# A change to a kernel

A Trainium2 kernel in raw Bass. Each change is traced through the code before it is run; then its result is given, and at the end why.

## The inputs

From the reference program:

~~~python
D_MODEL = 1024
BATCH = 1
SEQ = 512
DEPTH = 2
D_MIX = D_MODEL
RET_HEADS = 8
RET_DK = 64
RET_DV = 64
RET_CHUNK = 128
ROPE_BASE = 10000.0
NSA_HEADS = 8
NSA_KV_HEADS = 2
NSA_GROUP = NSA_HEADS // NSA_KV_HEADS
NSA_DH = 64
CMP_BLOCK = 32
CMP_STRIDE = 16
CMP_HIDDEN = 4 * NSA_DH
SLC_BLOCK = 64
SLC_TOPN = 16
WINDOW = 512
Q_BLOCK = 128
D_FF = 2816
CONV_WIDTH = 3
RMS_EPS = 1e-6
SEL_FORCE = 1e3
NEG_INF = -1e30
IN_SPLITS = (RET_HEADS * RET_DK, RET_HEADS * RET_DK, RET_HEADS * RET_DV, RET_HEADS * RET_DV, NSA_HEADS * NSA_DH, 6 * NSA_KV_HEADS * NSA_DH, 3 * NSA_HEADS)
IN_COLS = 2 * RET_HEADS * RET_DK + 2 * RET_HEADS * RET_DV + NSA_HEADS * NSA_DH + 6 * NSA_KV_HEADS * NSA_DH + 3 * NSA_HEADS
kernel_name = 'hybrid_retnet_nsa_convffn_sandwich'
_drawn_inputs = setup_inputs
def setup_inputs(seed: int = 0) -> dict:
    key = jax.random.key(seed)
    ks = jax.random.split(key, 24)
    nrm = lambda k, shape, s: jax.random.normal(k, shape, jnp.float32) * s
    gain = lambda k: 1.0 + 0.05 * jax.random.normal(k, (DEPTH, D_MODEL), jnp.float32)
    L = CMP_BLOCK * NSA_DH
    return {
        'x': nrm(ks[0], (BATCH, SEQ, D_MODEL), 1.0),
        'ln_mix_pre': gain(ks[1]),
        'ln_mix_post': gain(ks[2]),
        'ln_ffn_pre': gain(ks[3]),
        'ln_ffn_post': gain(ks[4]),
        'w_in': nrm(ks[5], (DEPTH, D_MODEL, IN_COLS), D_MODEL ** -0.5),
        'w_out': nrm(ks[6], (DEPTH, D_MIX, D_MODEL), D_MIX ** -0.5),
        'cmp_k_pos': nrm(ks[7], (DEPTH, CMP_BLOCK, NSA_DH), 0.1),
        'cmp_k_w1': nrm(ks[8], (DEPTH, L, CMP_HIDDEN), L ** -0.5),
        'cmp_k_b1': nrm(ks[9], (DEPTH, CMP_HIDDEN), 0.01),
        'cmp_k_w2': nrm(ks[10], (DEPTH, CMP_HIDDEN, NSA_DH), CMP_HIDDEN ** -0.5),
        'cmp_k_b2': nrm(ks[11], (DEPTH, NSA_DH), 0.01),
        'cmp_v_pos': nrm(ks[12], (DEPTH, CMP_BLOCK, NSA_DH), 0.1),
        'cmp_v_w1': nrm(ks[13], (DEPTH, L, CMP_HIDDEN), L ** -0.5),
        'cmp_v_b1': nrm(ks[14], (DEPTH, CMP_HIDDEN), 0.01),
        'cmp_v_w2': nrm(ks[15], (DEPTH, CMP_HIDDEN, NSA_DH), CMP_HIDDEN ** -0.5),
        'cmp_v_b2': nrm(ks[16], (DEPTH, NSA_DH), 0.01),
        'ffn_w_up': nrm(ks[17], (DEPTH, D_MODEL, 2 * D_FF), D_MODEL ** -0.5),
        'ffn_conv_w': nrm(ks[18], (DEPTH, CONV_WIDTH, 2 * D_FF), CONV_WIDTH ** -0.5),
        'ffn_conv_b': nrm(ks[19], (DEPTH, 2 * D_FF), 0.01),
        'ffn_w_down': nrm(ks[20], (DEPTH, D_FF, D_MODEL), D_FF ** -0.5),
    }
def setup_inputs(seed=0):
    import zlib
    import numpy as np
    out = dict(_drawn_inputs(seed))
    spreads = {}
    factors = {'cmp_k_pos': 6.716,
     'cmp_k_b1': 64.0,
     'cmp_k_b2': 64.0,
     'cmp_v_b1': 8.0,
     'cmp_v_b2': 4.471,
     'ffn_conv_b': 4.197}
    for name, (base, spread) in spreads.items():
        noise = np.random.default_rng([zlib.crc32(name.encode()), seed]).standard_normal(out[name].shape)
        drawn = base * np.exp(spread * noise) if base else spread * noise
        out[name] = jnp.asarray(drawn.astype(out[name].dtype))
    for name, factor in factors.items():
        out[name] = (out[name] * factor).astype(out[name].dtype)
    return out
~~~

## The kernel

This version passes the check below. Parts that the changes do not touch are left out, as marked.

~~~python
from contextlib import ExitStack
import numpy as np
import concourse.bass as bass
from concourse import mybir
F32 = mybir.dt.float32
F32R = mybir.dt.float32r
BF16 = mybir.dt.bfloat16
ACT = mybir.ActivationFunctionType
ALU = mybir.AluOpType
AXX = mybir.AxisListType.X
P = 128
DEPTH, SEQ, D = 2, 512, 1024
T = SEQ // P
KD = D // P
RH, DK = 8, 64
NH, NKV, DH = 8, 2, 64
# ... lines 17 to 19 left out
NCP = 32
HID = 4 * DH
FF = 2816
KF = FF // P
# ... lines 24 to 27 left out
EB = 3
CW = 1024
RING = 4
C_T = 0
# ... lines 32 to 38 left out
C_WO = C_F2 + 6
C_UP = C_WO + 8
C_DN = C_UP + 2 * KF
NCH = C_DN + KF
# ... lines 43 to 64 left out
def build(nc, x_in, wstream, gains, pars, b2v_in, consts, x_out):
    ctx = ExitStack()
    with ctx:
        def sb(name, shape, dt=F32, stack=ctx):
            return stack.enter_context(nc.sbuf_tensor(name, shape, dt))
        sems = {}
        def sem(name, per_layer, start=0):
            s = ctx.enter_context(nc.semaphore(name))
            sems[name] = (s, per_layer, start)
            return s
        def upto(s, layer, count):
            per, start = next((n, f) for q, n, f in sems.values() if q is s)
            assert count + start > 0, s
            return layer * per + (count + start)
# ... lines 79 to 83 left out
        act_hi = sb("act_hi", [P, KD, SEQ], F32R)
        act_lo = sb("act_lo", [P, KD, SEQ], F32R)
        raw = sb("raw", [P, RING, CW])
        w_hi = sb("w_hi", [P, RING, CW], F32R)
        w_lo = sb("w_lo", [P, RING, CW], F32R)
        g_mix_pre = sb("g_mix_pre", [P, D])
        g_rest = sb("g_rest", [P, 3, D])
# ... lines 91 to 99 stand in the diff
        head_ms = sb("head_ms", [P, RH])
        s_max = sb("s_max", [P, EB, G])
        s_bias = sb("s_bias", [P, EB, G])
# ... lines 103 to 106 left out
        VS = sb("VS", [P, T, 2 * NKV, 2 * DH], F32R)
# ... lines 108 to 112 left out
        with ExitStack() as ret:
# ... lines 114 to 127 left out
            with ExitStack() as early:
                h = sb("h", [P, 2, D], F32, early)
                mix = sb("mix", [P, D], F32, early)
# ... lines 131 to 135 left out
        with ExitStack() as att:
# ... lines 137 to 139 left out
            KL = sb("KL", [P, 2 * NKV, SEQ], F32R, att)
# ... lines 141 to 148 left out
        bank = ctx.enter_context(nc.psum_tensor("bank", [P, 8, 512], F32))
# ... lines 150 to 163 left out
        w_used = sem("w_used", NCH, start=RING)
        const_loaded = sem("const_loaded", 0)
        const_cast = sem("const_cast", 0)
# ... lines 167 to 179 stand in the diff
        th_ready = sem("th_ready", 4)
        sg_ready = sem("sg_ready", 4)
        vg_act = sem("vg_act", 8)
# ... lines 183 to 207 left out
        y_step = sem("y_step", 8)
# ... lines 209 to 233 left out
        wo_done = sem("wo_done", 6)
# ... lines 235 to 237 left out
        g_ready = sem("g_ready", KF, start=1)
        gh = sem("gh", KF)
        gl = sem("gl", KF)
        dn_done = sem("dn_done", T - 1)
        stored = sem("stored", 0)
        Y_BANK = (4, 5, 2, 3)
        UNITS = [(i, g, b) for i in range(T) for g in range(NKV) for b in range(2)]
        ITEMS = []
        UNIT_ITEMS = []
# ... lines 247 to 253 left out
        FIRST_OF_V = {v: min(k for k, it in enumerate(ITEMS) if it[1] == v) for v in range(T * NKV)}
        LAST_OF_V = {v: max(k for k, it in enumerate(ITEMS) if it[1] == v) for v in range(T * NKV)}
        last_turn = lambda n: max(k for k, it in enumerate(ITEMS) if it[0] == n)
        SCORES_AT = {}
        for n in range(2, NU):
            for p in range(2):
                before = UNIT_ITEMS[n - 2]
                SCORES_AT[n, p] = max([before[0] + p * (len(before) // 2)]
                                      + [SCORES_AT[q] + 1 for q in ((n - 1, p),) if q in SCORES_AT])
                assert SCORES_AT[n, p] + 2 <= UNIT_ITEMS[n][0]
# ... lines 264 to 276 stand in the diff
        def chunk_used(eng, layer, c):
            eng.wait_ge(w_used, layer * NCH + (c + 1 + RING))
        def tile_done(eng, layer, done, block_no, t, last_chunk):
            if t < T - 1:
                eng.wait_ge(done, upto(done, layer, (T - 1) * block_no + t + 1))
            else:
                chunk_used(eng, layer, last_chunk)
        block = ctx.enter_context(nc.Block())
        @block.sync
        def _(sp):
# ... lines 287 to 289 left out
            sp.dma_start(g_mix_pre[:], gains[0, 0:1, 0:D].broadcast_to([P, D])).then_inc(mixpre_loaded, 16)
# ... lines 291 to 322 left out
        def _(pool):
            pool.sem_inc(lo_ready, RING)
            pool.sem_inc(rstd_step, 1)
            nc.gpsimd.memset(minus_half[:], -0.5).then_inc(half_set, 1)
            nc.gpsimd.memset(eps1[:], EPS).then_inc(half_set, 1)
            nc.gpsimd.memset(eps4[:], 4.0 * EPS).then_inc(half_set, 1)
            pool.wait_ge(half_set, 3)
            def split_lo(layer, c):
                s = c % RING
                pool.wait_ge(hi_ready, upto(hi_ready, layer, c + 1))
                slot_free(pool, w_used, layer, c)
                nc.gpsimd.tensor_tensor(w_lo[:, s, :], raw[:, s, :], r32(w_hi[:, s, :]), ALU.subtract)\
                    .then_inc(lo_ready, 1)
            def split_lo_quad(layer, quad):
                for s in range(RING):
                    pool.wait_ge(hi_ready, layer * NCH + quad * RING + (s + 1))
# ... lines 339 to 367 stand in the diff
                for c in range(C_F0, C_F2 + 4):
                    split_lo(l, c)
# ... lines 370 to 381 stand in the diff
                    i = UNITS[n][0]
                    pool.wait_ge(r_step, upto(r_step, l, 6 * n + 3 * p + 3))
                    for r in (2 * p, 2 * p + 1):
                        e = E[:, n % EB, r, 0:P * (i + 1)]
                        nc.gpsimd.tensor_tensor(e, e, s_rec[:, n % EB, r:r + 1].broadcast_to([P, P * (i + 1)]),
                                                ALU.mult).then_inc(p_scaled, 1)
                def out_rest(v):
                    i, g = v // NKV, v % NKV
                    dst = (slice(None), slice(4 + 2 * g, 6 + 2 * g), slice(i * P, (i + 1) * P))
                    pool.wait_ge(oh_done, upto(oh_done, l, v + 1))
                    nc.gpsimd.tensor_tensor(act_lo[dst], o_f[:], r32(act_hi[dst]), ALU.subtract).then_inc(ol_done, 1)
# ... lines 393 to 395 left out
                for n in range(NU):
                    for k in UNIT_ITEMS[n]:
                        if k - 3 in LAST_OF_V.values():
                            out_rest(ITEMS[k - 3][1])
# ... lines 400 to 422 stand in the diff
                s = c % RING
                act.wait_ge(raw_loaded[s], upto(raw_loaded[s], layer, 16 * (c // RING + 1)))
                slot_free(act, w_used, layer, c)
                nc.scalar.activation(w_hi[:, s, :], raw[:, s, :], ACT.Copy).then_inc(hi_ready, 1)
            def hi_quad(layer, quad, s):
# ... lines 428 to 456 stand in the diff
                act_halves(l, T - 1, T - 1)
                for blk in range(5):
                    for c in range(4 * blk + 4, 4 * blk + 8):
                        hi(l, c)
                    if blk == 2:
                        for t in range(T):
                            tile_done(act, l, t_done, 2, t, 11)
                            nc.scalar.activation(rv[:, t, :], bank[:, 4 + t, :], ACT.Copy).then_inc(rv_ready, 1)
                    if blk == 3:
# ... lines 466 to 550 left out
                def exps(n, p):
# ... lines 552 to 556 left out
                    for r in (2 * p, 2 * p + 1):
                        nc.scalar.activation(E[:, n % EB, r, 0:P * (i + 1)], bank[:, r, 0:P * (i + 1)],
                                             ACT.Exp, bias=s_bias[:, n % EB, r:r + 1], scale=SM,
                                             accum_out=s_sum[:, n % EB, r:r + 1]).then_inc(e_done, 1)
                def p_round(k):
                    rows = NCP if ITEMS[k][0] is None else P
# ... lines 563 to 582 left out
                for n in range(NU):
                    for k in UNIT_ITEMS[n]:
# ... lines 585 to 587 left out
                        if k - 2 in LAST_OF_V.values():
                            out_first(ITEMS[k - 2][1])
                        if k - 3 in LAST_OF_V.values():
# ... lines 591 to 607 stand in the diff
                    act.wait_ge(w_used, l * NCH + it * RING + (C_UP + 2 * p + s + 1 + RING))
                    act.wait_ge(g_ready, l * KF + it * 2 + 1)
                    col = it * 2 + (s * KF + p)
                    w2 = par[:, Q_CV:Q_CV + 8 * KF].rearrange("p (n q) -> p n q", q=4)
                    nc.scalar.activation(cv[:, p, s, :], bank[:, 2 * p + s, :], ACT.Identity,
                                         bias=w2[:, bass.ds(col, 1), 3], scale=w2[:, bass.ds(col, 1), 2])\
                        .then_inc(cv0, 1)
                def gelu(it, p):
                    act.wait_ge(cv_step, l * (4 * KF) + it * 8 + (4 * p + 2 + AHEAD))
                    nc.scalar.activation(cv[:, p, 0, :], cv[:, p, 0, :], ACT.Gelu_apprx_tanh)\
                        .then_inc(gelu_done, 1)
                with act.Fori(0, KF // 2) as it:
                    for p in range(2):
                        for s in range(2):
                            conv_first(it, p, s)
                            hi_quad(l, it + (C_UP // RING + 1), 2 * p + s)
                        gelu(it, p)
                for k in range(KF):
                    if k >= KD:
                        act.wait_ge(w_used, upto(w_used, l, C_DN + k - KD + 1))
                    else:
                        act.wait_ge(w_used, upto(w_used, l, C_DN))
                    act.wait_ge(g_ready, upto(g_ready, l, k + 1))
                    nc.scalar.activation(act_hi[:, k % KD, :], gff[:, k, :], ACT.Copy).then_inc(gh, 1)
                    if C_DN + k + RING - 3 < NCH and k >= 3:
# ... lines 633 to 650 stand in the diff
                    dve.wait_ge(act_h, upto(act_h, layer, 2 * n + k2 + 1))
# ... lines 652 to 678 stand in the diff
                def rotate(m, dst, t, b):
                    at = 16 * m + 4 * t
                    src = bank[:, b, :].rearrange("p (h a f) -> p h a f", h=RH, a=2)
                    tmp = rtmp[:].rearrange("p (h a f) -> p h a f", h=RH, a=2)
                    wide = lambda tab: tab[:, t, :].unsqueeze(1).broadcast_to([P, RH, DK // 2])
                    tile_done(dve, l, t_done, m, t, 4 * m + 3)
                    nc.vector.tensor_tensor(
                        dst[:, t, :].rearrange("p (h f) -> p h f", f=DK // 2),
                        bank[:, b, :].rearrange("p (h f) -> p h f", f=DK // 2),
                        cos[:, t, :].unsqueeze(1).broadcast_to([P, 2 * RH, DK // 2]), ALU.mult)\
                        .then_inc(rot_step, 1)
                    dve.wait_ge(rot_step, upto(rot_step, l, at))
                    nc.vector.tensor_tensor(tmp[:, :, 0, :], src[:, :, 1, :], wide(nsin), ALU.mult)\
                        .then_inc(rot_step, 1)
# ... lines 693 to 733 left out
                def states(n):
# ... lines 735 to 744 left out
                    nc.vector.tensor_tensor(kvt[:], kv, bd, ALU.mult).then_inc(state_step, 1)
                    dve.wait_ge(ro_done, upto(ro_done, l, n + 1))
                    nc.vector.tensor_tensor(state[:], state[:], decay.unsqueeze(2).broadcast_to([P, 4, P]),
                                            ALU.mult).then_inc(state_step, 1)
                    dve.wait_ge(state_step, upto(state_step, l, at + 2))
                    nc.vector.tensor_tensor(state[:], state[:], kvt[:], ALU.add).then_inc(state_step, 1)
                def head_norms(n):
                    dve.wait_ge(osq_ready, upto(osq_ready, l, n + 1))
                    if n:
                        dve.wait_ge(rstd_step, upto(rstd_step, l, RS_RET(n - 1) + 1))
                    nc.vector.reduce_sum(head_ms[:], osq[:].rearrange("p (h e) -> p h e", h=RH), AXX)\
                        .then_inc(head_sum, 1)
                def outputs(n):
# ... lines 758 to 764 stand in the diff
                def z_build(s):
                    if s == 0:
                        nc.vector.memset(zf[:, :, :, NC:NCP], 0.0).then_inc(z_step, 1)
# ... lines 768 to 770 left out
                    for half in range(2):
                        rows = slice(half * DH, (half + 1) * DH)
                        for g in range(NKV):
                            src = bank[g * DH:(g + 1) * DH, s, :].rearrange("p (c m a) -> p m a c", m=8, a=2)
                            for m8 in range(2):
                                pos = par[rows, Q_POS + 16 * s + 8 * m8:Q_POS + 16 * s + 8 * m8 + 8]
                                nc.vector.tensor_tensor(
                                    zf[rows, 8 * m8:8 * m8 + 8, g, 0:NC], src[:, :, half, m8:m8 + NC],
                                    pos.unsqueeze(2).broadcast_to([DH, 8, NC]), ALU.add).then_inc(z_step, 1)
# ... lines 780 to 810 left out
                for f in range(2):
                    for g in range(NKV):
                        for half in range(2):
                            if g + half == 0:
                                dve.wait_ge(k_h, upto(k_h, l, 4 * (f + 1)))
                            rows = slice(half * DH, (half + 1) * DH)
# ... lines 817 to 855 left out
                def p_rest(k):
                    rows = NCP if ITEMS[k][0] is None else P
# ... lines 858 to 887 left out
                for a in range(2):
                    last = nc.vector.tensor_tensor(
# ... lines 890 to 906 left out
                nc.vector.tensor_tensor(cE[:], cE[:], c_rec[:].unsqueeze(2).broadcast_to([P, NR, NCP]),
                                        ALU.mult).then_inc(c_step, 1)
                for n in range(NU):
                    for k in UNIT_ITEMS[n]:
                        for unit, p in pairs_at(k - 2):
                            factors(unit, p)
                        p_rest(k)
                        for unit, p in pairs_at(k):
                            maxima(unit, p)
# ... lines 916 to 935 stand in the diff
                    for p in range(2):
                        for s in range(2):
                            col = it * 2 + (s * KF + p)
                            y = cv[:, p, s, :]
                            u = bank[:, 2 * p + s, :]
                            dve.wait_ge(cv0, l * (2 * KF) + it * 4 + (2 * p + s + 1))
                            nc.vector.scalar_tensor_tensor(
                                out=y[:, 1:SEQ], in0=u[:, 0:SEQ - 1], scalar=taps[:, bass.ds(col, 1), 1],
                                in1=y[:, 1:SEQ], op0=ALU.mult, op1=ALU.add).then_inc(cv_step, 1)
                            dve.wait_ge(cv_step, l * (4 * KF) + it * 8 + (4 * p + 2 * s + 1 + AHEAD))
                            nc.vector.scalar_tensor_tensor(
                                out=y[:, 2:SEQ], in0=u[:, 0:SEQ - 2], scalar=taps[:, bass.ds(col, 1), 0],
                                in1=y[:, 2:SEQ], op0=ALU.mult, op1=ALU.add).then_inc(cv_step, 1)
                        dve.wait_ge(cv_step, l * (4 * KF) + it * 8 + (4 * p + 4 + AHEAD))
                        dve.wait_ge(gelu_done, l * KF + it * 2 + (p + 1))
                        nc.vector.tensor_tensor(gff[:, bass.ds(it * 2 + p, 1), :].rearrange("p a c -> p (a c)"),
                                                cv[:, p, 0, :], cv[:, p, 1, :], ALU.mult).then_inc(g_ready, 1)
                for k in range(KF):
# ... lines 954 to 962 stand in the diff
            def arrived(layer, c):
                pe.wait_ge(lo_ready, upto(lo_ready, layer, c + 1))
            def passes(a, b):
                return ((a[0], b[0]), (a[0], b[1]), (a[1], b[0]))
            def turn_h(layer, n, t):
                pe.wait_ge(h_ready, upto(h_ready, layer, n + 1))
                for k in range(KD):
# ... lines 970 to 994 stand in the diff
                for k in range(KD):
                    cols = slice(k * P, (k + 1) * P)
                    for n, (a, v) in enumerate(passes((w_hi[:, s, cols], w_lo[:, s, cols]),
                                                      (act_hi[:, k, :], act_lo[:, k, :]))):
                        last = mm(bank[:, b, :], a, v, start=(k == 0 and n == 0), stop=(k == KD - 1 and n == 2))
                last.then_inc(w_used, 1)
            pe.sem_inc(w_used, RING)
# ... lines 1002 to 1010 stand in the diff
                            pe.wait_ge(act_l, upto(act_l, l, 2 * t + 2))
                        if blk == 1:
                            pe.wait_ge(act_l, upto(act_l, l, 8))
                        if blk == 2:
                            pe.wait_ge(rot_step, upto(rot_step, l, 4 * t + 3))
                        if blk == 3:
                            pe.wait_ge(rot_step, upto(rot_step, l, 16 + 4 * t + 3))
# ... lines 1018 to 1024 stand in the diff
                    pe.wait_ge(sg_ready, upto(sg_ready, l, 4))
                    if n:
                        pe.wait_ge(qk_copied, upto(qk_copied, l, 2 * n))
                        pe.wait_ge(qx_ready, upto(qx_ready, l, n))
                    else:
                        pe.wait_ge(rot_step, upto(rot_step, l, 32))
                    for m, src in ((0, qr), (1, kr)):
                        for a in range(4):
                            last = nc.tensor.transpose(bank[:, 2 + m, a * P:(a + 1) * P],
                                                       src[:, n, a * P:(a + 1) * P], ident)
                        last.then_inc(qk_turned, 1)
                def scores(n):
# ... lines 1037 to 1041 left out
                    for hd in range(RH):
                        rows = slice((hd % 2) * DK, (hd % 2 + 1) * DK)
                        last = mm(bank[:, 4 + hd % 2, (hd // 2) * P:(hd // 2 + 1) * P],
# ... lines 1045 to 1047 left out
                def ret_out(n):
                    if n:
                        pe.wait_ge(state_step, upto(state_step, l, 3 * n - 2))
                    if n < T - 1:
                        pe.wait_ge(vz_ready, upto(vz_ready, l, n + 1))
                        for a in range(4):
                            last = mm(bank[:, 7, a * P:(a + 1) * P], kr[:, n, a * P:(a + 1) * P],
# ... lines 1055 to 1061 left out
                    for a in range(4):
# ... lines 1063 to 1065 left out
                        for m in range(2):
                            hd = 2 * a + m
                            last = mm(bank[:, 6, hd * DK:(hd + 1) * DK], stm[:, hd, :],
# ... lines 1069 to 1071 left out
                def first_layer(s, c):
# ... lines 1073 to 1080 left out
                    for m in range(2):
                        for kk in range(4):
                            k = 4 * j + kk
                            cols = slice(kk * HID + m * P, kk * HID + (m + 1) * P)
# ... lines 1085 to 1150 left out
                def pair_scores(n, p):
# ... lines 1152 to 1158 left out
                    for r in (2 * p, 2 * p + 1):
# ... lines 1160 to 1164 left out
                        last = mm(dst, q, KL[:, 2 * b + g, 0:P * (i + 1)], start=False, stop=True,
                                  skip_group_check=True)
                    last.then_inc(s_done, 1)
                def turn_p(k):
# ... lines 1169 to 1173 left out
                    if n is None:
                        pe.wait_ge(c_step, upto(c_step, l, 9))
                        for r in range(G):
                            last = nc.tensor.transpose(bank[0:NCP, 4 + k % 2, r * P:(r + 1) * P],
                                                       cE[:, v * G + r, :], ident)
                    else:
                        for r in range(G):
                            if j == 0:
                                pe.wait_ge(p_scaled, upto(p_scaled, l, G * n + r + 1))
                            last = nc.tensor.transpose(bank[:, 4 + k % 2, r * P:(r + 1) * P],
                                                       E[:, n % EB, r, j * P:(j + 1) * P], ident)
                    last.then_inc(pt_done, 1)
                def product(k):
                    n, v, j = ITEMS[k]
                    first = k == FIRST_OF_V[v]
# ... lines 1189 to 1194 left out
                    if n is None:
                        pe.wait_ge(vc_l, upto(vc_l, l, 1))
                        g = v % NKV
                        w, rows = VcS[:, g, :], NCP
                    else:
                        i, g, b = UNITS[n]
                        w, rows = VS[:, j, 2 * b + g, :], P
# ... lines 1202 to 1217 left out
                for half in range(2):
                    def before(t, half=half):
                        if half == 0 and t == 0:
# ... lines 1221 to 1228 stand in the diff
                    for s in range(RING):
                        pe.wait_ge(act_l, upto(act_l, l, 16))
                        pe.wait_ge(lo_ready, l * NCH + it * RING + (C_UP + s + 1 + RING))
                        pe.wait_ge(cv_step, l * (4 * KF) + it * 8 + (2 * s + 2))
                        for k in range(KD):
                            cols = slice(k * P, (k + 1) * P)
                            for n, (a, v) in enumerate(passes((w_hi[:, s, cols], w_lo[:, s, cols]),
                                                              (act_hi[:, k, :], act_lo[:, k, :]))):
                                last = mm(bank[:, s, :], a, v, start=(k == 0 and n == 0),
# ... lines 1238 to 1257 stand in the diff
    inv = f(1.0) / f(10000.0) ** np.linspace(0.0, 1.0, DK // 2, dtype=f)
    ang = (np.arange(SEQ, dtype=f)[:, None] * inv[None, :]).astype(f)
    tab = lambda a: a.astype(f).reshape(T, P, DK // 2).transpose(1, 0, 2).reshape(P, -1)
    out[:, O_COS:O_SIN], out[:, O_SIN:O_NSIN], out[:, O_NSIN:O_DM] = tab(np.cos(ang)), tab(np.sin(ang)), tab(-np.sin(ang))
    log_g = np.log(f(1.0) - f(2.0) ** (f(-5.0) - np.arange(RH, dtype=f))).astype(f)
    i = np.arange(P, dtype=f)
    diff = i[None, :] - i[:, None]
    scale = f(DK ** -0.5)
# ... lines 1266 to 1279 left out
def _stream(w_in, w_out, kw1, vw1, w_up, w_down):
# ... lines 1281 to 1290 left out
    col = lambda s: w_in[:, :, kv + s * NKV * DH:kv + (s + 1) * NKV * DH]
# ... lines 1292 to 1300 left out
    for half in range(2):
# ... lines 1302 to 1345 left out
~~~

## The check

Each version is built for the chip and then run in the instruction-level simulator with its race detector on. The run must end, and the outputs must be finite and agree with the reference within bounds. A version can fail by a data race, a semaphore race, a deadlock, NaN or inf, wrong values, a read of memory that it has not written, or a refusal by the build. The simulator fills memory that was never written with NaN and refuses most reads of bytes that still belong to an earlier tile. The race detector takes semaphore waits and drains, with what follows from them, as order. Queue order serves between TensorE's matmuls and transposes, except in the row-tile case below; on another engine it does not order a compute instruction's write after an earlier compute instruction's read, whatever the distance. It also counts as data races, when nothing orders them, two engines on one PSUM bank and 32-partition quadrant, reads included; two matmuls from different row tiles of one tiling mode into one bank and quadrant; and two Pool instructions in which different Q7 cores both read or both write the same 16 partitions, the cores being counted from each operand's start partition. A wait on an engine's compute instruction covers its earlier compute instructions. Most reads of SBUF or PSUM bytes last written under another tensor's name are refused, padding included.

## Change 1, to the kernel above

~~~diff
--- before.py
+++ after.py
@@ -91,9 +91,12 @@
         par = sb("par", [P, NPAR])
         b2v = sb("b2v", [NCP, DH])
         gate = sb("gate", [P, T, 3 * NH])
-        sq_sum = sb("sq_sum", [P, 2])
-        mean_eps = sb("mean_eps", [P, RH])
-        rstd = sb("rstd", [P, RH])
+        sq_sum = sb("sq_sum", [P, 24])
+        mean = sb("mean", [P, 4 * T])
+        mean_eps = sb("mean_eps", [P, 4 * T])
+        rstd = sb("rstd", [P, 4 * T])
+        head_eps = sb("head_eps", [P, RH])
+        head_rstd = sb("head_rstd", [P, RH])
         minus_half = sb("minus_half", [P, RH])
         eps1 = sb("eps1", [P, 1])
         eps4 = sb("eps4", [P, RH])
@@ -167,13 +170,13 @@
         half_set = sem("half_set", 0)
         mixpre_loaded = sem("mixpre_loaded", 16)
         par_loaded = sem("par_loaded", 48)
-        sq_done = sem("sq_done", 24)
+        sq_done = sem("sq_done", 24, start=1)
         rstd_step = sem("rstd_step", 48, start=1)
         h_ready = sem("h_ready", 8, start=1)
         h_turned = sem("h_turned", 8)
         act_h = sem("act_h", 16)
         act_l = sem("act_l", 16)
-        x_step = sem("x_step", 24, start=1)
+        x_step = sem("x_step", 24, start=13)
         t_done = sem("t_done", 15)
         rot_step = sem("rot_step", 32, start=1)
         rv_ready = sem("rv_ready", 4)
@@ -264,13 +267,14 @@
         pairs_at = lambda k: [q for q, at in SCORES_AT.items() if at == k]
         RS_PRE1 = lambda t: 2 * t
         RS_RET = lambda n: 8 + 2 * n
-        RS_POST1 = lambda t: 16 + 5 * t
-        RS_PRE2 = lambda t: 19 + 5 * t
         RS_POST2 = lambda t: 36 + 3 * t
         SQ_PRE1 = lambda t: t
-        SQ_POST1 = lambda t: 4 + 3 * t
-        SQ_PRE2 = lambda t: 6 + 3 * t
         SQ_POST2 = lambda t: 16 + 2 * t
+        MID_NORMS = [("post", 0), ("post", 1), ("pre", 0), ("post", 2), ("pre", 1), ("post", 3), ("pre", 2), ("pre", 3)]
+        RS_MID, SQ_MID, rs, sq = {}, {}, 16, 4
+        for what in MID_NORMS:
+            RS_MID[what], SQ_MID[what] = rs, sq
+            rs, sq = (rs + 3, sq + 2) if what[0] == "post" else (rs + 2, sq + 1)
         def slot_free(eng, s, layer, c):
             before = c - RING if c >= RING else max(range(c, NCH, RING)) - NCH
             eng.wait_ge(s, layer * NCH + (before + 1 + RING))
@@ -339,29 +343,24 @@
                     pool.wait_ge(w_used, layer * NCH + quad * RING + (s + 1))
                     nc.gpsimd.tensor_tensor(w_lo[:, s, :], raw[:, s, :], r32(w_hi[:, s, :]),
                                             ALU.subtract).then_inc(lo_ready, 1)
-            def inv_root(layer, step, n, source, eps):
-                nc.gpsimd.tensor_tensor(mean_eps[:, 0:n], source, eps, ALU.add).then_inc(rstd_step, 1)
+            def inv_root(layer, step, source, eps, with_eps, out):
+                nc.gpsimd.tensor_tensor(with_eps, source, eps, ALU.add).then_inc(rstd_step, 1)
                 pool.wait_ge(rstd_step, upto(rstd_step, layer, step + 1))
-                nc.gpsimd.tensor_tensor(rstd[:, 0:n], mean_eps[:, 0:n], minus_half[:, 0:n], ALU.pow)\
+                nc.gpsimd.tensor_tensor(out, with_eps, minus_half[:, 0:out.shape[-1]], ALU.pow)\
                     .then_inc(rstd_step, 1)
-            def inv_root_pre(layer, step, sq, rstd_free):
-                rstd_free()
-                pool.wait_ge(rstd_step, upto(rstd_step, layer, step))
+            def inv_root_pre(layer, step, sq, col):
                 pool.wait_ge(sq_done, upto(sq_done, layer, sq + 1))
-                inv_root(layer, step, 1, sq_sum[:, 0:1], eps1[:])
-            def inv_root_post(layer, step, sq, rstd_free):
-                rstd_free()
-                pool.wait_ge(rstd_step, upto(rstd_step, layer, step))
+                inv_root(layer, step, sq_sum[:, sq:sq + 1], eps1[:], mean_eps[:, col:col + 1], rstd[:, col:col + 1])
+            def inv_root_post(layer, step, sq, col):
                 pool.wait_ge(sq_done, upto(sq_done, layer, sq + 2))
-                nc.gpsimd.tensor_tensor(mean_eps[:, 1:2], sq_sum[:, 0:1], sq_sum[:, 1:2], ALU.add)\
-                    .then_inc(rstd_step, 1)
+                nc.gpsimd.tensor_tensor(mean[:, col:col + 1], sq_sum[:, sq:sq + 1], sq_sum[:, sq + 1:sq + 2],
+                                        ALU.add).then_inc(rstd_step, 1)
                 pool.wait_ge(rstd_step, upto(rstd_step, layer, step + 1))
-                inv_root(layer, step + 1, 1, mean_eps[:, 1:2], eps1[:])
+                inv_root(layer, step + 1, mean[:, col:col + 1], eps1[:], mean_eps[:, col:col + 1],
+                         rstd[:, col:col + 1])
             with pool.Fori(0, DEPTH) as l:
                 for t in range(T):
-                    inv_root_pre(l, RS_PRE1(t), SQ_PRE1(t),
-                                 (lambda t=t: pool.wait_ge(h_ready, upto(h_ready, l, t))) if t else
-                                 (lambda: pool.wait_ge(x_step, upto(x_step, l, 0))))
+                    inv_root_pre(l, RS_PRE1(t), SQ_PRE1(t), 4 * t)
                     split_lo(l, t)
                 with pool.Fori(1, C_F0 // RING) as quad:
                     split_lo_quad(l, quad)
@@ -370,12 +369,10 @@
                     if c in RET_NORM_AFTER:
                         n = RET_NORM_AFTER[c]
                         pool.wait_ge(head_sum, upto(head_sum, l, n + 1))
-                        pool.wait_ge(rstd_step, upto(rstd_step, l, RS_RET(n)))
                         if n:
                             pool.wait_ge(y_step, upto(y_step, l, 2 * n - 1))
-                        else:
-                            pool.wait_ge(h_ready, upto(h_ready, l, 4))
-                        inv_root(l, RS_RET(n), RH, head_ms[:], eps4[:])
+                            pool.wait_ge(rstd_step, upto(rstd_step, l, RS_RET(n)))
+                        inv_root(l, RS_RET(n), head_ms[:], eps4[:], head_eps[:], head_rstd[:])
                 for c in range(C_F2 + 4, C_WO + RING):
                     split_lo(l, c)
                 def scale(n, p):
@@ -400,23 +397,23 @@
                         for unit, p in pairs_at(k - 2):
                             scale(unit, p)
                 out_rest(T * NKV - 1)
-                for c in range(C_WO + RING, C_UP + 3):
+                for c in range(C_WO + RING, C_UP):
                     split_lo(l, c)
-                for t in range(T):
-                    inv_root_post(l, RS_POST1(t), SQ_POST1(t),
-                                  (lambda t=t: pool.wait_ge(h_ready, upto(h_ready, l, 4 + t))) if t else
-                                  (lambda: pool.wait_ge(y_step, upto(y_step, l, 8))))
-                    inv_root_pre(l, RS_PRE2(t), SQ_PRE2(t),
-                                 lambda t=t: pool.wait_ge(x_step, upto(x_step, l, 3 * t + 2)))
-                split_lo(l, C_UP + 3)
+                for what, t in MID_NORMS:
+                    if (what, t) == ("post", T - 1):
+                        split_lo(l, C_UP)
+                    if what == "post":
+                        inv_root_post(l, RS_MID[what, t], SQ_MID[what, t], 4 * t + 1)
+                    else:
+                        inv_root_pre(l, RS_MID[what, t], SQ_MID[what, t], 4 * t + 2)
+                for c in range(C_UP + 1, C_UP + RING):
+                    split_lo(l, c)
                 with pool.Fori(C_UP // RING + 1, NCH // RING) as quad:
                     split_lo_quad(l, quad)
                 for c in range(NCH // RING * RING, NCH):
                     split_lo(l, c)
                 for t in range(T):
-                    inv_root_post(l, RS_POST2(t), SQ_POST2(t),
-                                  (lambda t=t: pool.wait_ge(x_step, upto(x_step, l, 12 + 3 * (t - 1) + 2))) if t else
-                                  (lambda: pool.wait_ge(h_ready, upto(h_ready, l, 8))))
+                    inv_root_post(l, RS_POST2(t), SQ_POST2(t), 4 * t + 3)
         @block.scalar
         def _(act):
             def hi(layer, c):
@@ -428,29 +425,27 @@
                 act.wait_ge(raw_loaded[s], layer * sems[f"raw_loaded{s}"][1] + quad * 16 + 16)
                 act.wait_ge(w_used, layer * NCH + quad * RING + (s + 1))
                 nc.scalar.activation(w_hi[:, s, :], raw[:, s, :], ACT.Copy).then_inc(hi_ready, 1)
-            def square_pre(layer, t, sq, rs_before):
-                rs_before()
+            def square_pre(layer, t, sq):
+                act.wait_ge(sq_done, upto(sq_done, layer, sq))
                 nc.scalar.activation(junk[:], x[:, t, :], ACT.Square, scale=D ** -0.5,
-                                     accum_out=sq_sum[:, 0:1]).then_inc(sq_done, 1)
-            def square_post(layer, t, sq, rs_before):
-                rs_before()
+                                     accum_out=sq_sum[:, sq:sq + 1]).then_inc(sq_done, 1)
+            def square_post(layer, t, sq):
                 for half in range(2):
                     act.wait_ge(sq_done, upto(sq_done, layer, sq + half))
                     nc.scalar.activation(junk[:, 0:512], bank[:, t + 4 * half, :], ACT.Square, scale=D ** -0.5,
-                                         accum_out=sq_sum[:, half:half + 1]).then_inc(sq_done, 1)
+                                         accum_out=sq_sum[:, sq + half:sq + half + 1]).then_inc(sq_done, 1)
             def act_halves(layer, n, t):
                 act.wait_ge(h_turned, upto(h_turned, layer, n + 1))
                 for k2 in range(2):
                     nc.scalar.activation(act_hi[:, 4 * k2:4 * k2 + 4, t * P:(t + 1) * P],
                                          bank[:, t + 4 * k2, :].rearrange("p (k c) -> p k c", k=4),
                                          ACT.Copy).then_inc(act_h, 1)
+            act.sem_inc(sq_done, 1)
             act.wait_ge(const_loaded, 16 * (1 + T))
             with act.Fori(0, DEPTH) as l:
                 for t in range(T):
-                    if t:
-                        square_pre(l, t, SQ_PRE1(t), lambda: act.wait_ge(rstd_step, upto(rstd_step, l, RS_PRE1(t - 1) + 1)))
-                    else:
-                        square_pre(l, t, SQ_PRE1(t), lambda: act.wait_ge(x_step, upto(x_step, l, 0)))
+                    act.wait_ge(x_step, upto(x_step, l, 3 * (t + 1) - 12))
+                    square_pre(l, t, SQ_PRE1(t))
                     hi(l, t)
                     if t:
                         act_halves(l, t - 1, t - 1)
@@ -591,17 +586,20 @@
                             out_round(ITEMS[k - 3][1])
                 out_first(T * NKV - 1)
                 out_round(T * NKV - 1)
-                for c in range(C_WO + RING, C_UP + 3):
+                for c in range(C_WO + RING, C_UP):
                     hi(l, c)
-                for t in range(T):
-                    tile_done(act, l, wo_done, 1, t, C_WO + 7)
-                    square_post(l, t, SQ_POST1(t),
-                                (lambda: act.wait_ge(rstd_step, upto(rstd_step, l, RS_PRE2(t - 1) + 1))) if t else
-                                (lambda: act.wait_ge(rstd_step, upto(rstd_step, l, RS_PRE1(3) + 1))))
-                    act.wait_ge(x_step, upto(x_step, l, 3 * t + 3))
-                    square_pre(l, t, SQ_PRE2(t), lambda: act.wait_ge(rstd_step, upto(rstd_step, l, RS_POST1(t) + 1)))
-                    if t:
-                        act_halves(l, 4 + t - 1, t - 1)
+                for what, t in MID_NORMS:
+                    if (what, t) == ("post", T - 1):
+                        for c in range(C_UP, C_UP + 3):
+                            hi(l, c)
+                    if what == "post":
+                        tile_done(act, l, wo_done, 1, t, C_WO + 7)
+                        square_post(l, t, SQ_MID[what, t])
+                    else:
+                        act.wait_ge(x_step, upto(x_step, l, 3 * t + 3))
+                        square_pre(l, t, SQ_MID[what, t])
+                        if t:
+                            act_halves(l, 4 + t - 1, t - 1)
                 act_halves(l, 4 + T - 1, T - 1)
                 hi(l, C_UP + 3)
                 def conv_first(it, p, s):
@@ -633,18 +631,16 @@
                         hi(l, C_DN + k + RING - 3)
                 for t in range(T):
                     tile_done(act, l, dn_done, 0, t, NCH - 1)
-                    square_post(l, t, SQ_POST2(t),
-                                (lambda: act.wait_ge(rstd_step, upto(rstd_step, l, RS_POST2(t - 1) + 1))) if t else
-                                (lambda: act.wait_ge(rstd_step, upto(rstd_step, l, RS_PRE2(3) + 1))))
+                    square_post(l, t, SQ_POST2(t))
         @block.vector
         def _(dve):
             def minus(out, a, b):
                 return nc.vector.tensor_tensor(out, a, b, ALU.subtract)
-            def normalise(layer, n, t, gain, rs):
+            def normalise(layer, n, t, gain, rs, col):
                 if n % 4 >= 2:
                     dve.wait_ge(h_turned, upto(h_turned, layer, n - 1))
                 dve.wait_ge(rstd_step, upto(rstd_step, layer, rs + 2))
-                nc.vector.scalar_tensor_tensor(out=h[:, t % 2, :], in0=x[:, t, :], scalar=rstd[:, 0:1],
+                nc.vector.scalar_tensor_tensor(out=h[:, t % 2, :], in0=x[:, t, :], scalar=rstd[:, col:col + 1],
                                                in1=gain, op0=ALU.mult, op1=ALU.mult).then_inc(h_ready, 1)
             def act_rests(layer, n, t):
                 for k2 in range(2):
@@ -652,27 +648,28 @@
                     minus(act_lo[:, 4 * k2:4 * k2 + 4, t * P:(t + 1) * P],
                           bank[:, t + 4 * k2, :].rearrange("p (k c) -> p k c", k=4),
                           r32(act_hi[:, 4 * k2:4 * k2 + 4, t * P:(t + 1) * P])).then_inc(act_l, 1)
-            def add_branch(layer, base, t, gain, rs, slot):
+            def add_branch(layer, base, t, gain, rs, col):
+                dve.wait_ge(x_step, upto(x_step, layer, base))
                 dve.wait_ge(rstd_step, upto(rstd_step, layer, rs + 3))
                 for half in range(2):
                     cols = slice(512 * half, 512 * half + 512)
-                    nc.vector.scalar_tensor_tensor(out=h[:, slot, cols], in0=bank[:, t + 4 * half, :],
-                                                   scalar=rstd[:, 0:1], in1=gain[:, cols],
+                    nc.vector.scalar_tensor_tensor(out=mix[:, cols], in0=bank[:, t + 4 * half, :],
+                                                   scalar=rstd[:, col:col + 1], in1=gain[:, cols],
                                                    op0=ALU.mult, op1=ALU.mult).then_inc(x_step, 1)
                 dve.wait_ge(x_step, upto(x_step, layer, base + 2))
-                nc.vector.tensor_tensor(x[:, t, :], x[:, t, :], h[:, slot, :], ALU.add).then_inc(x_step, 1)
+                nc.vector.tensor_tensor(x[:, t, :], x[:, t, :], mix[:], ALU.add).then_inc(x_step, 1)
             dve.sem_inc(cv_step, AHEAD)
-            for s in (x_step, rot_step, h_ready, g_ready):
+            for s in (rot_step, h_ready, g_ready):
                 dve.sem_inc(s, 1)
+            dve.sem_inc(x_step, 13)
             dve.wait_ge(const_loaded, 16 * (1 + T))
             nc.vector.tensor_copy(ident_b[:], ident).then_inc(const_cast, 1)
             nc.vector.tensor_copy(causal_b[:], const[:, O_CA:O_CM]).then_inc(const_cast, 1)
             nc.vector.tensor_copy(cmask_b[:], const[:, O_CM:NCONST]).then_inc(const_cast, 1)
             with dve.Fori(0, DEPTH) as l:
                 dve.wait_ge(mixpre_loaded, upto(mixpre_loaded, l, 16))
-                dve.wait_ge(x_step, upto(x_step, l, 0))
                 for t in range(T):
-                    normalise(l, t, t, g_mix_pre[:], RS_PRE1(t))
+                    normalise(l, t, t, g_mix_pre[:], RS_PRE1(t), 4 * t)
                     if t:
                         act_rests(l, t - 1, t - 1)
                 act_rests(l, T - 1, T - 1)
@@ -758,7 +755,7 @@
                     dve.wait_ge(rstd_step, upto(rstd_step, l, RS_RET(n) + 2))
                     y = qr[:, n, :].rearrange("p (h e) -> p h e", h=RH)
                     nc.vector.tensor_tensor(y, bank[:, 6, :].rearrange("p (h e) -> p h e", h=RH),
-                                            rstd[:].unsqueeze(2).broadcast_to([P, RH, DK]), ALU.mult)\
+                                            head_rstd[:].unsqueeze(2).broadcast_to([P, RH, DK]), ALU.mult)\
                         .then_inc(y_step, 1)
                     dve.wait_ge(y_step, upto(y_step, l, 2 * n + 1))
                     nc.vector.tensor_tensor(qr[:, n, :], qr[:, n, :], sg[:, n, :], ALU.mult).then_inc(y_step, 1)
@@ -916,20 +913,14 @@
                         if k - 2 in LAST_OF_V.values():
                             out_sum(ITEMS[k - 2][1])
                 out_sum(T * NKV - 1)
-                for t in range(T):
-                    if t >= 1:
-                        dve.wait_ge(h_turned, upto(h_turned, l, 4 + t))
-                    add_branch(l, 3 * t, t, g_rest[:, 0, :], RS_POST1(t), (t + 1) % 2)
-                    if t:
+                for what, t in MID_NORMS:
+                    if what == "post":
+                        add_branch(l, 3 * t, t, g_rest[:, 0, :], RS_MID[what, t], 4 * t + 1)
+                    else:
                         dve.wait_ge(x_step, upto(x_step, l, 3 * t + 3))
-                    else:
-                        dve.wait_ge(x_step, upto(x_step, l, 3))
-                    dve.wait_ge(rstd_step, upto(rstd_step, l, RS_PRE2(t) + 2))
-                    nc.vector.scalar_tensor_tensor(out=h[:, t % 2, :], in0=x[:, t, :], scalar=rstd[:, 0:1],
-                                                   in1=g_rest[:, 1, :], op0=ALU.mult, op1=ALU.mult)\
-                        .then_inc(h_ready, 1)
-                    if t:
-                        act_rests(l, 4 + t - 1, t - 1)
+                        normalise(l, 4 + t, t, g_rest[:, 1, :], RS_MID[what, t], 4 * t + 2)
+                        if t:
+                            act_rests(l, 4 + t - 1, t - 1)
                 act_rests(l, 4 + T - 1, T - 1)
                 taps = par[:, Q_CV:Q_CV + 8 * KF].rearrange("p (n q) -> p n q", q=4)
                 with dve.Fori(0, KF // 2) as it:
@@ -954,9 +945,7 @@
                     dve.wait_ge(gh, upto(gh, l, k + 1))
                     minus(act_lo[:, k % KD, :], gff[:, k, :], r32(act_hi[:, k % KD, :])).then_inc(gl, 1)
                 for t in range(T):
-                    if t:
-                        dve.wait_ge(x_step, upto(x_step, l, 12 + 3 * t))
-                    add_branch(l, 12 + 3 * t, t, g_rest[:, 2, :], RS_POST2(t), t % 2)
+                    add_branch(l, 12 + 3 * t, t, g_rest[:, 2, :], RS_POST2(t), 4 * t + 3)
         @block.tensor
         def _(pe):
             mm = nc.tensor.matmul
@@ -970,25 +959,28 @@
                     last = nc.tensor.transpose(bank[:, t + 4 * (k // 4), (k % 4) * P:(k % 4 + 1) * P],
                                                h[:, t % 2, k * P:(k + 1) * P], ident)
                 last.then_inc(h_turned, 1)
-            def token_block(layer, first, width, b0, done, before):
-                for c in range(4):
+            def token_block(layer, first, width, b0, done, before, by_tile=False, turn=None):
+                order = [(c, t) for t in range(T) for c in range(4)] if by_tile else \
+                        [(c, t) for c in range(4) for t in range(T)]
+                for c, t in order:
+                    if c == 0 and turn:
+                        turn(t)
                     arrived(layer, first + c)
-                    for t in range(T):
-                        if c == 0:
-                            before(t)
-                        for kk in range(2):
-                            k = 2 * c + kk
-                            s = (first + c) % RING
-                            cols = slice(kk * width, (kk + 1) * width)
-                            rows = (act_hi[:, k, t * P:(t + 1) * P], act_lo[:, k, t * P:(t + 1) * P])
-                            w = (w_hi[:, s, cols], w_lo[:, s, cols])
-                            for n, (a, b) in enumerate(passes(rows, w)):
-                                last = mm(bank[:, b0 + t, 0:width], a, b, start=(k == 0 and n == 0),
-                                          stop=(k == KD - 1 and n == 2))
-                        if t == T - 1:
-                            last.then_inc(w_used, 1)
-                        elif c == 3:
-                            last.then_inc(done, 1)
+                    if c == 0:
+                        before(t)
+                    for kk in range(2):
+                        k = 2 * c + kk
+                        s = (first + c) % RING
+                        cols = slice(kk * width, (kk + 1) * width)
+                        rows = (act_hi[:, k, t * P:(t + 1) * P], act_lo[:, k, t * P:(t + 1) * P])
+                        w = (w_hi[:, s, cols], w_lo[:, s, cols])
+                        for n, (a, b) in enumerate(passes(rows, w)):
+                            last = mm(bank[:, b0 + t, 0:width], a, b, start=(k == 0 and n == 0),
+                                      stop=(k == KD - 1 and n == 2))
+                    if t == T - 1:
+                        last.then_inc(w_used, 1)
+                    elif c == 3:
+                        last.then_inc(done, 1)
             def feature_tile(layer, c, b):
                 s = c % RING
                 arrived(layer, c)
@@ -1002,9 +994,10 @@
             pe.wait_ge(const_loaded, 16 * (1 + T))
             pe.wait_ge(const_cast, 3)
             with pe.Fori(0, DEPTH) as l:
-                pe.wait_ge(x_step, upto(x_step, l, 0))
-                for t in range(T):
+                def turn_pre1(t):
+                    pe.wait_ge(x_step, upto(x_step, l, 3 * (t + 1) - 12))
                     turn_h(l, t, t)
+                turn_pre1(0)
                 def before_t(blk):
                     def f(t):
                         if blk == 0:
@@ -1018,7 +1011,9 @@
                         if blk == 4:
                             pe.wait_ge(rv_ready, upto(rv_ready, l, t + 1))
                     return f
-                for blk in range(4):
+                token_block(l, C_T, 512, 4, t_done, before_t(0), by_tile=True,
+                            turn=lambda t: turn_pre1(t + 1) if t + 1 < T else None)
+                for blk in range(1, 4):
                     token_block(l, C_T + 4 * blk, 512, 4 if blk % 2 == 0 else 0, t_done, before_t(blk))
                 token_block(l, C_TV, NTV, 4, t_done, before_t(4))
                 def turn_qk(n):
@@ -1221,8 +1216,13 @@
                             pe.wait_ge(ol_done, upto(ol_done, l, T * NKV))
                             pe.wait_ge(e_done, upto(e_done, l, G * NU))
                             pe.wait_ge(ptl, upto(ptl, l, NI))
-                    token_block(l, C_WO + 4 * half, 512, 4 * half, wo_done, before)
-                for t in range(T):
+                    def turn_done(t):
+                        if t == T - 1:
+                            pe.wait_ge(x_step, upto(x_step, l, 2))
+                            turn_h(l, 4, 0)
+                    token_block(l, C_WO + 4 * half, 512, 4 * half, wo_done, before, by_tile=(half == 1),
+                                turn=turn_done if half else None)
+                for t in range(1, T):
                     pe.wait_ge(x_step, upto(x_step, l, 3 * t + 2))
                     turn_h(l, 4 + t, t)
                 with pe.Fori(0, KF // 2) as it:
@@ -1238,20 +1238,23 @@
                                           stop=(k == KD - 1 and n == 2))
                         last.then_inc(w_used, 1)
                 pe.wait_ge(cv_step, upto(cv_step, l, 4 * KF))
-                for k in range(KF):
+                head = [(k, t) for k in range(KF - RING) for t in range(T)]
+                tail = [(k, t) for t in range(T) for k in range(KF - RING, KF)]
+                for k, t in head + tail:
                     s = (C_DN + k) % RING
-                    arrived(l, C_DN + k)
-                    pe.wait_ge(gl, upto(gl, l, k + 1))
-                    for t in range(T):
-                        rows = (act_hi[:, k % KD, t * P:(t + 1) * P], act_lo[:, k % KD, t * P:(t + 1) * P])
-                        for half in range(2):
-                            cols = slice(512 * half, 512 * half + 512)
-                            for n, (a, b) in enumerate(passes(rows, (w_hi[:, s, cols], w_lo[:, s, cols]))):
-                                last = mm(bank[:, t + 4 * half, :], a, b, start=(k == 0 and n == 0),
-                                          stop=(k == KF - 1 and n == 2))
-                        if k == KF - 1 and t < T - 1:
-                            last.then_inc(dn_done, 1)
-                    last.then_inc(w_used, 1)
+                    if t == 0:
+                        arrived(l, C_DN + k)
+                        pe.wait_ge(gl, upto(gl, l, k + 1))
+                    rows = (act_hi[:, k % KD, t * P:(t + 1) * P], act_lo[:, k % KD, t * P:(t + 1) * P])
+                    for half in range(2):
+                        cols = slice(512 * half, 512 * half + 512)
+                        for n, (a, b) in enumerate(passes(rows, (w_hi[:, s, cols], w_lo[:, s, cols]))):
+                            last = mm(bank[:, t + 4 * half, :], a, b, start=(k == 0 and n == 0),
+                                      stop=(k == KF - 1 and n == 2))
+                    if t == T - 1:
+                        last.then_inc(w_used, 1)
+                    elif k == KF - 1:
+                        last.then_inc(dn_done, 1)
 def _constants():
     f = np.float32
     out = np.zeros((P, NCONST), f)
~~~

### Trace

1. Hunks, in diff order.
 - Buffers: `sq_sum` 24 columns, `mean`, `mean_eps`, `rstd` 16 columns, new `head_eps` and `head_rstd`; under 300 bytes more per partition.
 - Semaphores: `sq_done` start=1, `x_step` start=13.
 - Tables: `RS_MID`, `SQ_MID` from `MID_NORMS`.
 - Pool: norms write one column each; several waits go; `C_UP` splits move.
 - ACT: squares chain on `sq_done`; same new order.
 - DVE: `add_branch` writes `mix`, not `h`; `x_step` incremented by 13.
 - PE: `token_block` gains `by_tile` and `turn`; transposes are interleaved; the down product has a tile-major tail.

2. Counts. RS_MID: post0 16, post1 19, pre0 22, post2 24, pre1 27, post3 29, pre2 32, pre3 34, ending at 36 = `RS_POST2(0)`. SQ_MID: 4, 6, 8, 9, 11, 12, 14, 15, ending at 16 = `SQ_POST2(0)`. Last post2 column is 23 of 24. Totals stay 48 and 24. Pool and ACT both walk `MID_NORMS`, so position and count agree.

3. Does start=13 fit? `upto(x_step, l, 3 * (t + 1) - 12)` gives 24l + 4, 7, 10, 13. In layer 0 the initial 13 passes all. In layer 1 they are 28, 31, 34, 37, the values after layer 0's post2 add of tiles 0 to 3 (13 + 12 + 3(t+1)). The assert sees at least 4. All x_step increments are DVE's. `act.sem_inc(sq_done, 1)` likewise matches its start, and precedes ACT's first wait for 1.

4. Removed Pool waits: can an old column be overwritten while read? In layer 1 `rstd[:, 4t]` is rewritten after `sq_done`, which follows ACT's square, which follows x_step of post2 tile t in layer 0. DVE's earlier reads precede that increment, and it in turn waited on Pool's `rstd_step`, covering Pool's own reads of `mean_eps` and `sq_sum`. Later columns have longer chains. Within a layer each column is written once. For RET, n=0 lost its waits; `head_sum` from DVE follows all of the previous layer's `head_rstd` reads. For n>0 `y_step 2n-1` covers DVE's read and `rstd_step RS_RET(n)` the own power. `minus_half[:, 0:out.shape[-1]]` is 1 or 8 wide, matching `out`.

5. ACT: `square_pre` waits `sq_done` for its predecessor, so consecutive writes of `junk` are ordered. Its `x` read has the x_step wait before it, 3t+3 in the middle.

6. Layer start, does tile-major order deadlock? PE: `turn_pre1(0)`; tile 0 first calls turn_pre1(1), then needs chunks 0 to 3. ACT at t=1 waits h_turned 1, at t=2 h_turned 2; both precede tile 0. At t=3 `hi(l, t)` comes before `act_halves(l, 2, 2)`, which needs h_turned 3. Pool's pre3 needs only square 3, then splits chunk 3. Tile 0 thus completes, then turn 2 is issued. DVE's normalise 3 waits h_turned 2, already met; `act_rests(2)` comes after it. No cycle.

7. PSUM there. Turn t+1 writes banks t+1 and t+5; tile t writes bank 4+t after `act_l` 2t+2, so DVE and ACT have left bank 4+t. Turn at a layer start waits for the previous layer's add of that same tile, which had read banks t and t+4; post2 of later tiles uses other banks. `act_halves(t+1)` writes other columns of `act_hi` than tile t reads.

8. Middle section. Half 1 of the output product uses banks 4 to 7. Tiles 0 to 2 increment `wo_done` 4, 5, 6. At t=3 PE waits `x_step` 2 and h_ready 5. DVE gets there through post0, post1, pre0, needing only tiles 0 and 1. ACT's and Pool's same prefixes wait for no weight of C_UP. So PE resumes. The transpose writes banks 0 and 4, which add_branch(0) has left, its square being earlier through rstd. `act_halves(l, 4, 0)` overwrites act_hi columns 0:128; PE's reads of those in tile 0 precede h_turned 5, and tile 3 reads 384:512. Closed.

9. ACT next: post2, pre1 (h_turned 5), then hi C_UP to C_UP+2, which need w_used of C_WO+4 to +6. Tile 3 increments them in chunk order without further ACT work. Pool splits C_UP before post3; its `hi` is earlier on ACT. Post3, pre2 and pre3 follow: act_halves 5 needs h_turned 6, given by PE's t=1 turn on x_step 5 and h_ready 6; normalise 6 waits h_turned 5, normalise 7 h_turned 6. The remaining splits C_UP+1 to +3 follow. No cycle; the SP load loop is left out.

10. `mix`: who owns its bytes? It is declared in `early`, so attention tensors may share them. In `add_branch` both halves are written before the add reads them, with the wait `base + 2`. The first write per layer follows rstd, square, wo_done, and PE's waits on `ol_done`, `e_done` and `ptl`, so attention readers precede it. `x_step` at `base` orders rewriting after the previous add's read. In post2 the gff and cv readers precede through gh, gl and dn_done. Tensors that reuse the bytes afterwards start after DVE increments. Whether a left-out line lets another name (`junk`, say) use this tensor cannot be seen.

11. `h` is now written only by `normalise`. Slot reuse at n=4, 5 follows h_turned 3 and 4 through act_h and act_l; n=0 of the next layer likewise. The x read of normalise in layer 1 is ordered by rstd, from sq_done, from x_step of its tile. The removed DVE wait is replaced by that chain.

12. Down product: head k=0..17, tail k=18..21 per tile. All four tail chunks must be resident: hi of chunk 21 is issued at k=20 and needs w_used of chunk 17, given by the head. gh of k=21 needs chunk 13. At t=0 the four `arrived` and `gl` waits cover later tiles. w_used still rises in chunk order, dn_done three times, and each bank has its one start and stop. `tile_done` then lets ACT read banks t and t+4 while PE writes other banks.

13. Weighing: orders, counts and banks close on the printed lines. Riskiest new access is `mix` in `add_branch`, closed by `dve.wait_ge(x_step, upto(x_step, layer, base))` and the wo_done chain; next is the early transpose in the output product, closed by the x_step 2 wait and the choice of t == T-1. The remaining doubt lies in left-out lines (uses of `mix`, the SP loop). The forecast is a pass.

Verdict before the run: it passes the check (chance of passing: 80 in 100).

### Result

The version passed the check.

## Why change 1 passed

A near version deadlocked:

~~~text
DeadlockException: Deadlock detected!
simulate(): machine quiescent with 8 timeline(s) still parked — deadlock:
  Core 0: ACT waits for PE, PE waits for DVE, DVE waits for PL, PL waits for ACT.
  The program has branches, so an instruction said to be still to come may never run.
  Core 0: ACT is stuck at I-1999 (Activation, kernel.py:420): w_used (Sem106) is 44 and must be >= 45. PE I-4381 (Matmult, kernel.py:972) adds 1 on each pass of its loop, and PE is stuck in that loop at I-6819; 69 more instructions would add to it.
[cut]
~~~

From that version to this one:

~~~diff
--- before.py
+++ after.py
@@ -398,12 +398,15 @@
                             scale(unit, p)
                 out_rest(T * NKV - 1)
-                for c in range(C_WO + RING, C_UP + 3):
+                for c in range(C_WO + RING, C_UP):
                     split_lo(l, c)
                 for what, t in MID_NORMS:
+                    if (what, t) == ("post", T - 1):
+                        split_lo(l, C_UP)
                     if what == "post":
                         inv_root_post(l, RS_MID[what, t], SQ_MID[what, t], 4 * t + 1)
                     else:
                         inv_root_pre(l, RS_MID[what, t], SQ_MID[what, t], 4 * t + 2)
-                split_lo(l, C_UP + 3)
+                for c in range(C_UP + 1, C_UP + RING):
+                    split_lo(l, c)
                 with pool.Fori(C_UP // RING + 1, NCH // RING) as quad:
                     split_lo_quad(l, quad)
@@ -584,7 +587,10 @@
                 out_first(T * NKV - 1)
                 out_round(T * NKV - 1)
-                for c in range(C_WO + RING, C_UP + 3):
+                for c in range(C_WO + RING, C_UP):
                     hi(l, c)
                 for what, t in MID_NORMS:
+                    if (what, t) == ("post", T - 1):
+                        for c in range(C_UP, C_UP + 3):
+                            hi(l, c)
                     if what == "post":
                         tile_done(act, l, wo_done, 1, t, C_WO + 7)
~~~

The riskiest place is the output product's second half. With `by_tile=(half == 1)`, chunks `C_WO + 4` to `C_WO + 7` are released only in the last tile, through `if t == T - 1: last.then_inc(w_used, 1)`. Before that tile PE runs `pe.wait_ge(x_step, upto(x_step, l, 2))` and `turn_h(l, 4, 0)`, which needs tile 0's squares on ACT, roots on Pool and normalise on DVE.

The near version ran `hi(l, c)` for `C_UP` to `C_UP + 2` before `MID_NORMS`. `hi` of `C_UP` needs the slot of `C_WO + 4`, so `w_used` at 4 + `C_WO` + 5. The message's 45 fits `C_WO` = 36 in layer 0; 44 means 40 chunks used. ACT was parked there, before any square of `MID_NORMS`. Pool likely waited for that chunk's `hi_ready`, DVE for Pool's root and PE for DVE: the printed cycle.

Here both loops stop at `C_UP`, and the guard `if (what, t) == ("post", T - 1)` places the ACT casts and Pool's `split_lo(l, C_UP)` after post0, post1 and pre0, all that PE's turn needs. The rule comes from the code and the message: an in-order engine must not wait for a release that depends on its own later work.

On a chip. No chip run of this version is shown, and a pass in the simulator leaves that open.

The trace in hindsight. The forecast was right. Step 8 decided it, with "ACT's and Pool's same prefixes wait for no weight of C_UP"; step 9 carried on with `C_WO+4` to `+6`, released by tile 3. The near version's message confirms that a wait for such a weight before that prefix deadlocks. Recounted: `RS_MID` ends at 36, `SQ_MID` at 16, the layer-1 `x_step` waits are 28, 31, 34 and 37, and chunk 21's cast at k=20 needs chunk 17. Step 10 rests partly on left-out lines, for what shares the bytes of `mix` and where `gff` and `cv` lie; step 9 leaves the SP loads unseen. The pass settles both doubts for the checker only.

To carry over. When a product is made tile-major, its weight slots are released only in the last tile. Check that no engine casts or splits the next weights into those slots before the work that this last tile itself waits for.
